# A change to a kernel

A Trainium2 kernel in raw Bass. Each change is traced through the code before it is run; then its result is given, and at the end why.

## The inputs

From the reference program:

~~~python
D_MODEL = 2048
BATCH = 1
SEQ = 512
DEPTH = 1
DEC_BATCH = 8
DEC_SEQ = 4
PAST_LEN = 4096
PAGE_SIZE = 128
HEAD_DIM = 128
N_META = 16
H_ATT = D_MODEL // 256
H_CONV = D_MODEL // 512
H_MLSTM = D_MODEL // 512
D_ATT = H_ATT * HEAD_DIM
D_CONV = H_CONV * HEAD_DIM
D_MLSTM = H_MLSTM * HEAD_DIM
D_MIX = D_ATT + D_CONV + D_MLSTM
CONV_WIDTH = 3
D_FF = 4 * D_MODEL
Q_BLOCK = 128
CHUNK = 128
D_IN = 3 * D_ATT + 3 * D_CONV + 4 * D_MLSTM + 2 * H_MLSTM
ALPHA = (2 * DEPTH) ** 0.25
BETA_INIT = (8 * DEPTH) ** -0.25
SB_SCALE = HEAD_DIM ** -0.5
SB_BIAS_INIT = -6.0
MLSTM_K_SCALE = HEAD_DIM ** -0.5
LN_EPS = 1e-5
RMS_EPS = 1e-6
kernel_name = 'hymba_sb_conv_mlstm_step'
_drawn_inputs = setup_inputs
def setup_inputs(seed: int = 0) -> dict:
    key = jax.random.key(seed)
    ks = jax.random.split(key, 23)
    f32 = jnp.float32
    n_pages = PAST_LEN // PAGE_SIZE
    n_phys = (DEC_BATCH * n_pages * 5) // 4
    def nrm(k, shape, scale=1.0):
        return jax.random.normal(k, shape, f32) * scale
    page_table = jax.random.permutation(ks[4], n_phys)[: DEC_BATCH * n_pages]
    page_table = page_table.reshape(DEC_BATCH, n_pages).astype(jnp.int32)
    return {
        'x_prompt': nrm(ks[0], (BATCH, SEQ, D_MODEL)),
        'x_sample': nrm(ks[1], (DEC_BATCH, DEC_SEQ, D_MODEL)),
        'cache_k': nrm(ks[2], (DEPTH, n_phys, PAGE_SIZE, H_ATT, HEAD_DIM)),
        'cache_v': nrm(ks[3], (DEPTH, n_phys, PAGE_SIZE, H_ATT, HEAD_DIM)),
        'page_table': page_table,
        'state_conv': nrm(ks[5], (DEPTH, DEC_BATCH, CONV_WIDTH - 1, D_CONV)),
        'state_C': nrm(ks[6], (DEPTH, DEC_BATCH, H_MLSTM, HEAD_DIM, HEAD_DIM), 0.1),
        'state_n': nrm(ks[7], (DEPTH, DEC_BATCH, H_MLSTM, HEAD_DIM), 0.1),
        'state_m': nrm(ks[8], (DEPTH, DEC_BATCH, H_MLSTM)),
        'meta_tokens': nrm(ks[9], (N_META, D_MODEL)),
        'w_in': nrm(ks[10], (DEPTH, D_MODEL, D_IN), D_MODEL ** -0.5),
        'sb_bias': SB_BIAS_INIT + nrm(ks[22], (DEPTH, H_ATT), 0.1),
        'conv_w': nrm(ks[11], (DEPTH, CONV_WIDTH, D_CONV), CONV_WIDTH ** -0.5),
        'b_i': nrm(ks[12], (DEPTH, H_MLSTM), 0.1),
        'b_f': 3.0 + nrm(ks[13], (DEPTH, H_MLSTM), 0.5),
        'g_mix': 1.0 + nrm(ks[14], (DEPTH, D_MIX), 0.05),
        'w_out': nrm(ks[15], (DEPTH, D_MIX, D_MODEL), BETA_INIT * D_MIX ** -0.5),
        'ln1_g': 1.0 + nrm(ks[16], (DEPTH, D_MODEL), 0.05),
        'ln1_b': nrm(ks[17], (DEPTH, D_MODEL), 0.02),
        'w_up': nrm(ks[18], (DEPTH, D_MODEL, D_FF), D_MODEL ** -0.5),
        'w_down': nrm(ks[19], (DEPTH, D_FF, D_MODEL), BETA_INIT * D_FF ** -0.5),
        'ln2_g': 1.0 + nrm(ks[20], (DEPTH, D_MODEL), 0.05),
        'ln2_b': nrm(ks[21], (DEPTH, D_MODEL), 0.02),
    }
def setup_inputs(seed=0):
    import zlib
    import numpy as np
    out = dict(_drawn_inputs(seed))
    spreads = {}
    factors = {'ln1_b': 2.687, 'ln2_b': 2.772}
    for name, (base, spread) in spreads.items():
        noise = np.random.default_rng([zlib.crc32(name.encode()), seed]).standard_normal(out[name].shape)
        drawn = base * np.exp(spread * noise) if base else spread * noise
        out[name] = __import__('jax').numpy.asarray(drawn.astype(out[name].dtype))
    for name, factor in factors.items():
        out[name] = (out[name] * factor).astype(out[name].dtype)
    return out
~~~

## The kernel

This version passes the check below. Parts that the changes do not touch are left out, as marked.

~~~python
from contextlib import ExitStack
import concourse.bass as bass
from concourse import mybir
F32 = mybir.dt.float32
F32R = mybir.dt.float32r
I32 = mybir.dt.int32
ALU = mybir.AluOpType
ACT = mybir.ActivationFunctionType
P = 128
D = 2048
KT = D // P
KH = KT // 2
NMETA, SEQ = 16, 512
TP = NMETA + SEQ
NB, NQ = 8, 4
NS = NB * NQ
T = TP + NS
HALF = T // 2
NTT = 5
TAIL = T - 4 * P
TM = T - NMETA
HALF_M = TM // 2
TT = [(t * P, P if t < 4 else TAIL) for t in range(NTT)]
TTM = [(t * P, P if t < 4 else NS) for t in range(NTT)]
HA, HC, HM = 8, 4, 4
HD = 128
NPAGE, PAGE = 32, 128
DFF = 4 * D
SCALE = HD ** -0.5
# ... lines 30 to 34 left out
U_MQ, U_MK, U_MV, U_MO = (3 * HA + 3 * HC + i * HM for i in range(4))
U_GATE = U_MO + HM
COL_GATE = U_GATE * HD
class Chain:
    def __init__(self, eng, sem, base=0):
        self.eng, self.sem, self.base, self.n = eng, sem, base, 0
    def __call__(self, ins):
        self.n += 1
        ins.then_inc(self.sem, 1)
# ... lines 44 to 58 left out
NSTEP = 8
# ... lines 60 to 102 left out
def phase_project(nc, dram, keep):
    ident, qs, o_dec = (keep[x] for x in ("ident", "qs", "o_dec"))
    base = keep["base"]
    keep["prj_sems"] = []
    RAW, WH, STAGE = 3, 3, 3
    XT = 4 * NTT
    with ExitStack() as ctx:
        def sb(name, shape, dt=F32):
            return ctx.enter_context(nc.sbuf_tensor("prj_" + name, shape, dt))
        def sem(name):
            keep["prj_sems"].append(nc.alloc_semaphore("prj_" + name))
            return keep["prj_sems"][-1]
# ... lines 115 to 128 left out
        cols = keep["cols"]
        b_col, e_col = (cols[:, i * NTT * HM:(i + 1) * NTT * HM].rearrange("p (t m) -> p t m", t=NTT) for i in range(2))
        dec8, bias8 = cols[0:NB, 2 * NTT * HM:2 * NTT * HM + HM], cols[:, 2 * NTT * HM + HM:2 * NTT * HM + HM + HA]
# ... lines 132 to 137 left out
        prob, left = sb("prob", [P, 1024]), sb("left", [P, 1025])
# ... lines 139 to 145 left out
        G = ps("G", [P, 4, 512])
        S = ps("S", [P, 2, 512])
        O, X = ps("O", [P, 512]), ps("X", [P, 512])
# ... lines 149 to 184 left out
        def _(sp):
# ... lines 186 to 188 left out
            for t, (t0, r) in enumerate(TT):
# ... lines 190 to 194 left out
                else:
                    sp.dma_start(x_nat[4][0:NMETA, :], xp[SEQ - NMETA:SEQ, :]).then_inc(x_in[4], 16)
                    sp.dma_start(x_nat[4][NMETA:TAIL, :], xs).then_inc(x_in[4], 16)
            def load_v(m):
# ... lines 199 to 202 left out
                step, half = divmod(m, 2)
# ... lines 204 to 217 left out
            def load_heads():
                sp.wait_ge(kt_done, NB * NSTEP)
                sp.dma_start(bias8, every_partition(dram["sb_bias"], HA)).then_inc(att_in, 16)
                for h in range(2):
                    for j, u in enumerate((U_Q, U_K, U_V)):
                        is_stored(sp, u + h)
                        sp.dma_start(keep["heads"][h][j], dram["prj_scratch"][u + h]).then_inc(att_in, 16)
# ... lines 225 to 227 left out
            def spill_x(n):
                half, g = divmod(n, 4)
# ... lines 230 to 261 left out
        def _(po):
            G_ = nc.gpsimd
            G_.memset(ident[:, :], 0.0).then_inc(consts, 1)
# ... lines 265 to 273 left out
            for quarter in range(4):
                ins = G_.iota(lane[32 * quarter:32 * (quarter + 1), :], pattern=[[0, NB * NSTEP]], base=0, channel_multiplier=1)
            ins.then_inc(consts, 1)
# ... lines 277 to 280 left out
            G_.tensor_tensor(key_rows[:, :], page_of_row[:, :], lane[:, :], ALU.add).then_inc(consts, 1)
            po.wait_ge(consts, 5)
            with nc.allow_non_contiguous_dma("128 words"):
                bias = dram["sb_bias"]
# ... lines 285 to 300 left out
            mask_tail, mask_lt = keep["mask_tail"], keep["mask_lt"]
            same = mask_tail[:, 512:T].rearrange("p (g j) -> p g j", j=NQ)
            G_.memset(mask_tail, 1.0).then_inc(consts, 1)
            G_.memset(mask_lt, 1.0).then_inc(consts, 1)
# ... lines 305 to 311 left out
            G_.memset(mask_tail[0:NMETA, 512:TP], 1.0).then_inc(consts, 1)
# ... lines 313 to 320 left out
        def _(pe):
            mm, tr = nc.tensor.matmul, nc.tensor.transpose
# ... lines 323 to 336 left out
            def product_of(n, u, j, nk, width, k0, first, end):
# ... lines 338 to 340 left out
                for half in range(2):
                    cols = half_columns(u, half)
# ... lines 343 to 392 left out
            def turn(b, half):
                pe.wait_ge(a_done, b + 1)
                if b + half > 0:
                    pe.wait_ge(aT_done, 2 * b + half)
# ... lines 397 to 400 left out
                last.then_inc(aT_ps, 1)
# ... lines 402 to 407 left out
            def turn_gates():
# ... lines 409 to 414 left out
                tr(S[0:NB, 0, 32:32 + HM], small[:, 64:64 + NB], ident[0:HM, 0:HM]).then_inc(gate_ps, 1)
# ... lines 416 to 433 left out
        def _(ac):
# ... lines 435 to 450 left out
            def evac(u):
# ... lines 452 to 463 left out
                if U_MO <= u < U_GATE:
                    ins = A(out, banks, ACT.Sigmoid)
                else:
                    ins = A(out, banks, ACT.Copy, scale=(SCALE if U_MK <= u < U_MV else 1.0))
                ins.then_inc(evac_done, 1)
# ... lines 469 to 472 left out
            def queries(b):
# ... lines 474 to 478 left out
                for quarter in range(4):
                    for db in range(4):
# ... lines 481 to 483 left out
                        ins = A(out, qs[32 * db:32 * (db + 1), :, NQ * b:NQ * (b + 1)].rearrange("p (j g) q -> p j g q", g=2), ACT.Copy)
                ins.then_inc(q_done, 1)
            def probabilities(b, half):
                ac.wait_ge(qk_done, NSTEP * b + 4 * half + 4)
                if b == 0 and half == 0:
                    ac.wait_ge(small_in, 16 * 8 * NJ)
                if b > 0 and half == 0:
                    ac.wait_ge(aT_ps, 2 * b)
                A(prob[:, 512 * half:512 * (half + 1)].rearrange("p (s i r) -> p s r i", s=4, r=NR),
                  S[:, half, :].rearrange("p (s r i) -> p s r i", s=4, r=NR), ACT.Sigmoid, bias=brow[:, 0:1], scale=SCALE).then_inc(p_done, 1)
            def weights(b, half):
                ac.wait_ge(aT_ps, 2 * b + half + 1)
                if b > 0 and half == 0:
                    ac.wait_ge(av_done, 2 * NSTEP * b)
                A(aT[:, 4 * half:4 * half + 4, :, :, :].rearrange("p s j w c -> p (s j w c)"), X[:, :], ACT.Copy).then_inc(aT_done, 1)
# ... lines 499 to 504 left out
            for k in range(-QCHUNK, NSLOT):
# ... lines 506 to 531 left out
                if k == TAIL_SLOT + 3:
# ... lines 533 to 535 left out
                    A(x1, lf, ACT.Ln, bias=1.0).then_inc(gate_act, 1)
# ... lines 537 to 543 left out
        def _(dv):
# ... lines 545 to 568 left out
            def kept(b, half):
                dv.wait_ge(p_done, 2 * b + half + 1)
# ... lines 571 to 582 left out
            def take_output(b):
                dv.wait_ge(oT_ps, b + 1)
                for g in range(2):
                    src = X[:, g * HD:(g + 1) * HD].rearrange("p (j c) -> p j c", j=NJ)[:, :, NQ * g:NQ * (g + 1)]
                    ins = V.tensor_copy(o_dec[:, g:HA:2, NQ * b:NQ * (b + 1)], src)
                ins.then_inc(o_taken, 1)
# ... lines 589 to 591 left out
            def gates_before_log():
# ... lines 593 to 596 left out
                V.memset(cols[:, 0:2 * NTT * HM + HM], 0.0)
                step(V.memset(m_run, 1.0))
            def gates_scanned():
# ... lines 600 to 602 left out
                step(V.tensor_tensor_scan(cf, m_run, lf, 0.0, ALU.mult, ALU.add))
                V.tensor_copy(x1, ig)
                V.tensor_copy(f, lf)
                step(V.tensor_tensor(seg_tmp, seg(lf), m0, ALU.add))
                V.scalar_tensor_tensor(x1[:, 0:1], lf[:, 0:1], 0.0, ig[:, 0:1], ALU.add, ALU.max)
# ... lines 608 to 610 left out
                step(V.tensor_tensor_scan(m_run, f, x1, 0.0, ALU.add, ALU.max))
# ... lines 612 to 615 left out
                for q in range(NQ):
                    ins = V.tensor_tensor(f[:, q:NS:NQ], seg(fade, q), m0, ALU.add)
                ins.then_inc(gate_dve, 1)
            def gate_columns():
                dv.wait_ge(gate_ps, 1)
                for n, out in enumerate((b_col, e_col)):
                    V.tensor_copy(out[:, 0:4, :], S[:, 0, 64 * n:64 * n + 4 * HM].rearrange("p (t m) -> p t m", t=4))
                    V.tensor_copy(out[0:TAIL, 4, :], S[0:TAIL, 0, 64 * n + 4 * HM:64 * n + 5 * HM])
                V.tensor_copy(dec8, S[0:NB, 0, 32:32 + HM])
            for k in range(-QCHUNK, NSLOT):
# ... lines 626 to 635 left out
                if s == 5 and 0 <= b < NB:
                    kept(b, 0)
# ... lines 638 to 644 left out
def phase_mix(nc, dram, keep, rest):
    ident, ones, o_dec, g_mix, hT = keep["ident"], keep["ones"], keep["o_dec"], keep["g_mix"], keep["hT"]
    w_raw, wh0, wl0 = rest["raw"], rest["wh0"], rest["wl0"]
    prj = dram["prj_scratch"]
    with ExitStack() as ctx:
        def sb(name, shape, dt=F32):
            return ctx.enter_context(nc.sbuf_tensor("mix_" + name, shape, dt))
        def sem(name):
            return ctx.enter_context(nc.semaphore("mix_" + name))
        def ps(name, shape):
            return ctx.enter_context(nc.psum_tensor("mix_" + name, shape, F32))
        att = [[sb(f"att{s}{j}", [P, T]) for j in range(3)] for s in range(2)]
        heads = keep["heads"] + [att[h % 2] for h in range(2, HA)]
        cnv = [[sb(f"cnv{s}{j}", [P, T]) for j in range(3)] for s in range(2)]
        mls = [[sb(f"mls{s}{j}", [P, T]) for j in range(4)] for s in range(2)]
# ... lines 660 to 667 stand in the diff
        mask_tail, mask_lt = keep["mask_tail"], keep["mask_lt"]
        mask_le, mask_tail_le = sb("mask_le", [P, P]), sb("mask_tail_le", [TAIL, TAIL])
        tn = sb("tn", [TAIL, HA])
# ... lines 671 to 676 stand in the diff
        n0nat = sb("n0nat", [NB, HM, HD])
        n0T = sb("n0T", [P, HM, NB])
        csT = sb("csT", [P, HC, 2 * NB])
        cstate = sb("cstate", [2 * NB, HC * HD])
        sext = sb("sext", [P, NB * (2 + NQ)])
        uext, y = sb("uext", [P, T]), sb("y", [P, T])
        qsc = sb("qsc", [P, NB, TAIL])
# ... lines 684 to 686 left out
        wide = [TP, TP - P, TP - 2 * P, TP - 3 * P, TAIL]
        first = [sum(wide[0:k]) for k in range(NTT)]
        w_all = [shared[:, i * sum(wide):(i + 1) * sum(wide)] for i in range(2)]
        ws_all = shared[:, 2 * sum(wide):3 * sum(wide)]
# ... lines 691 to 695 left out
        vws = sb("vws", [TAIL, NB, HD])
# ... lines 697 to 699 left out
        sd, rs = [mls[0][0][:, 0:HALF_M], keep["sd_late"]], mls[0][1][:, 0:HALF_M]
# ... lines 701 to 704 left out
        G = [ps(f"G{i}", [P, 2, 512]) for i in range(2)]
        B4, B5, B6, B7 = (ps(f"B{i}", [P, 512]) for i in range(4, 8))
        S45 = [B4, B5]
        AT = [G[0][:, i, :] for i in range(2)]
        KV = [G[1][:, i, :] for i in range(2)]
        N = [G[0][:, t // 3, t % 3 * (HD + 1):(t % 3 + 1) * (HD + 1)] for t in range(NTT)]
        H4 = G[0][:, 1, 2 * (HD + 1):2 * (HD + 1) + TAIL]
        SCORE = [B4[:, 0:512], B6[:, 0:wide[1]], B4[:, 0:wide[2]], B5[:, 0:wide[3]], B5[:, 64:64 + TAIL]]
# ... lines 713 to 717 left out
        (small_in, state_in, consts, w_in, state_ps, state_taken, cols_taken, rows_in, kvT_done, kv_act, s_done, p_done, a_done,
         aT_ps, aT_done, o_ps, o_free, tail_done, dve, act, pool, cnew_ps, cout_done, conv_done,
         c0_ps, c0_copied, sml_ps, w_done, qsc_done, num_ps, den_done, hn_done, h_ps, h_done, vw_done,
         cp_ps, cs_ps, head_done, e_arg, e_done, m_out, sq_done, sq_ps, sd_done, rs_done, bc_ps,
         norm_done, w_hi0) = (sem(x) for x in (
             "small_in state_in consts w_in state_ps state_taken cols_taken rows_in kvT_done kv_act s_done p_done a_done "
             "aT_ps aT_done o_ps o_free tail_done dve act pool cnew_ps cout_done conv_done "
# ... lines 725 to 730 left out
        nc.clear_and_free_semaphores(keep["prj_sems"])
        block = ctx.enter_context(nc.Block(no_gpsimd_drain=True))
        HALVES = [slice(0, HALF_M), slice(HALF_M, TM)]
        ORDER = (4, 3, 2, 1, 0)
        ML_ORDER = (0, 4, 1, 2, 3)
        ITEMS = NTT * HA
# ... lines 737 to 782 left out
        def _(pe):
            mm, tr = nc.tensor.matmul, nc.tensor.transpose
            def turn_states():
                pe.wait_ge(state_in, 32)
                for c in range(HC):
                    tr(B7[:, 128 + c * 2 * NB:128 + (c + 1) * 2 * NB], cstate[:, c * P:(c + 1) * P], ident[0:2 * NB, 0:2 * NB])
                for m in range(HM):
                    last = tr(B7[:, 192 + m * NB:192 + (m + 1) * NB], n0nat[:, m, :], ident[0:NB, 0:NB])
                last.then_inc(state_ps, 1)
            def natural(v_T, k_T, v_bank, k_bank, tails):
                for t in range(4):
                    tr(v_bank[:, t * P:(t + 1) * P], v_T[:, t * P:(t + 1) * P], ident[:, :])
                for n, src in enumerate((v_T, k_T)):
                    tr(tails[0:TAIL, n * P:(n + 1) * P], src[:, 4 * P:T], ident[:, :])
                for t in range(4):
                    last = tr(k_bank[:, t * P:(t + 1) * P], k_T[:, t * P:(t + 1) * P], ident[:, :])
                last.then_inc(kvT_done, 1)
            def scores(i):
                h, n = divmod(i, NTT)
                t = ORDER[n]
                q_T, k_T, v_T = heads[h]
                if n == 0:
                    if h >= 2:
# ... lines 806 to 814 stand in the diff
                    last = mm(S45[(t + 1) % 2][:, 0:w], q_T[:, t * P:w], k_T[:, 0:w], start=True, stop=True)
                last.then_inc(s_done, 1)
            def turn(i):
                h, n = divmod(i, NTT)
                t = ORDER[n]
                r = TT[t][1]
                pe.wait_ge(a_done, i + 1)
                if i >= 2:
                    pe.wait_ge(aT_done, i - 1)
                if n == 0:
                    pe.wait_ge(kv_act, h + 1)
# ... lines 826 to 832 stand in the diff
                t = ORDER[n]
                r = TT[t][1]
                pe.wait_ge(aT_done, i + 1)
                if n == 0:
                    pe.wait_ge(kv_act, h + 1)
                if n == 1 and h > 0:
                    pe.wait_ge(o_free, h)
                elif n == 1:
                    pe.wait_ge(state_taken, 1)
                out = B6[:, 256:256 + TAIL] if t == 4 else B7[:, t * P:(t + 1) * P]
                for k in range(t + 1):
                    kr = TT[k][1]
                    aT = attnT4[0:kr, k, :] if t == 4 else attnT[n % 2][0:kr, k, :]
                    last = mm(out, kvn[h % 2][0:kr, 0, k, :], aT, start=(k == 0), stop=(k == t))
                last.then_inc(o_ps, 1)
            for i in range(ITEMS + 3):
                h, n = divmod(i, NTT)
                if i < ITEMS:
# ... lines 851 to 853 left out
                if 0 <= i - 2 < ITEMS:
                    turn(i - 2)
                if i < ITEMS and n == 0:
                    q_T, k_T, v_T = heads[h]
                    if h > 0:
                        pe.wait_ge(tail_done, h)
                    natural(v_T, k_T, KV[0], KV[1], B6)
# ... lines 861 to 864 left out
            def begin(m):
                q_T, k_T, v_T, o_T = mls[m % 2]
# ... lines 867 to 869 left out
                natural(v_T, k_T, KV[0], KV[1], B6)
            def similar(m, k):
                q_T, k_T, v_T, o_T = mls[m % 2]
                k0, kr = TT[k]
                if k == 0:
                    mm(SCORE[0], k_T[:, 0:P], q_T[:, 0:512], start=True, stop=True)
                    return mm(B5[:, 0:NMETA], k_T[:, 0:P], q_T[:, 512:TP], start=True, stop=True)
                end = T if k == 4 else TP
                return mm(SCORE[k][0:kr, :], k_T[:, k0:k0 + kr], q_T[:, k0:end], start=True, stop=True)
            def turn_state(m):
                pe.wait_ge(kv_act, HA + m + 1)
                pe.wait_ge(c0_in[m % 2], 16 * (m // 2 + 1))
                for b in range(NB):
                    last = tr(KV[b // 4][:, b % 4 * P:(b % 4 + 1) * P], c0[m % 2][:, b, :], ident[:, :])
                last.then_inc(c0_ps, 1)
            def gather(m):
# ... lines 886 to 889 left out
                for t, (t0, r) in enumerate(TT):
# ... lines 891 to 894 left out
                    else:
                        mm(N[4][0:TAIL, :], ws[4][0:TAIL, :], v[0:TAIL, 4, :], start=True, stop=False)
# ... lines 897 to 909 left out
            def update_prompt(m):
# ... lines 911 to 913 left out
                for k in range(NTT):
                    kr = NMETA if k == 4 else P
                    mm(B7[:, 0:P], vwp[0:kr, k, :], k_nat[0:kr, k, :], start=(k == 0), stop=(k == 4))
                for k in range(NTT):
                    kr = NMETA if k == 4 else P
# ... lines 919 to 922 left out
            def update_samples(m):
                k_nat = kn[m % 2]
                for b in range(NB):
                    last = mm(G[0][:, b // 4, b % 4 * P:(b % 4 + 1) * P], vws[:, b, :], k_nat[0:TAIL, 4, :],
# ... lines 927 to 963 left out
            for c in range(HC):
                last = tr(B4[0:2 + 2 * NB, c * P:(c + 1) * P], cnew[:, c, :], ident[:, :])
# ... lines 966 to 977 left out
        def _(ac):
            A = nc.scalar.activation
            step = Chain(ac, act)
            def sigmoid(i):
                h, n = divmod(i, NTT)
                t = ORDER[n]
                r = TT[t][1]
                w = T if t == 4 else (t + 1) * P
# ... lines 986 to 998 stand in the diff
                t = ORDER[n]
                r = TT[t][1]
                bank = AT[i % 2]
                ac.wait_ge(aT_ps, i + 1)
                if t == 4:
                    if h > 0:
                        ac.wait_ge(o_ps, NTT * (h - 1) + 1)
                    A(attnT4[:, 0:4, :], bank[:, 0:4 * r].rearrange("p (k r) -> p k r", k=4), ACT.Copy)
                    A(attnT4[0:r, 4, :], bank[0:r, 4 * r:5 * r], ACT.Copy).then_inc(aT_done, 1)
                else:
                    if i >= 3:
                        ac.wait_ge(o_ps, i - 1 if n >= 3 else i - 2)
                    A(attnT[n % 2][:, 0:t + 1, :], bank[:, 0:(t + 1) * P].rearrange("p (k r) -> p k r", k=t + 1),
                      ACT.Copy).then_inc(aT_done, 1)
            A(ident_r[:, :], ident[:, :], ACT.Copy)
            ac.wait_ge(cols_taken, 1)
            for i in range(ITEMS + 3):
                h, n = divmod(i, NTT)
                if i < ITEMS:
                    sigmoid(i)
                if 0 <= i - 2 < ITEMS:
                    copy_aT(i - 2)
                if i < ITEMS and n == 0:
# ... lines 1022 to 1028 left out
                    A(out[0:TAIL, :, 4, :], B6[0:TAIL, 0:2 * HD].rearrange("p (n d) -> p n d", n=2), ACT.Copy).then_inc(kv_act, 1)
# ... lines 1030 to 1038 left out
            for m in range(HM):
# ... lines 1040 to 1046 left out
                A(v[0:TAIL, 4, 0:HD], B6[0:TAIL, 0:HD], ACT.Copy)
                A(k_nat[:, 0:4, :], KV[1][:, :].rearrange("p (t d) -> p t d", t=4), ACT.Copy)
                A(k_nat[0:TAIL, 4, :], B6[0:TAIL, HD:2 * HD], ACT.Copy).then_inc(kv_act, 1)
                for n, k in enumerate(ML_ORDER):
                    kr = TT[k][1]
                    ac.wait_ge(e_arg, NTT * m + n + 1)
                    A(wm[k][0:kr, :], wm[k][0:kr, :], ACT.Exp).then_inc(e_done, 1)
# ... lines 1054 to 1070 left out
                for n in range(2):
                    ins = A(c0T[:, 4 * n:4 * n + 4, 0:HD], KV[n].rearrange("p (b v) -> p b v", b=4), ACT.Copy)
                ins.then_inc(c0_copied, 1)
# ... lines 1074 to 1080 left out
                for k in range(NTT):
                    kr = NMETA if k == 4 else P
                    last_col = TP - 1 - TT[k][0]
                    A(vwp[0:kr, k, :], v[0:kr, k, 0:HD], ACT.Copy, scale=wm[k][0:kr, last_col:last_col + 1])
                for b in range(NB):
                    col = NMETA + NQ * b + NQ - 1
                    ins = A(vws[:, b, :], v[0:TAIL, 4, 0:HD], ACT.Copy, scale=wm[4][0:TAIL, col:col + 1])
                ins.then_inc(vw_done, 1)
# ... lines 1089 to 1098 left out
                for t, (t0, r) in enumerate(TT):
                    ins = A(hn[0:r, t, :], N[t][0:r, 0:HD], ACT.Copy, scale=inv[0:r, t:t + 1])
                ins.then_inc(hn_done, 1)
            ac.wait_ge(h_done, HM)
            square(KT - 1)
            ac.wait_ge(sq_ps, KT // 4)
            for c in range(2):
                A(sd[c], G[1][:, c, 0:HALF_M], ACT.Sqrt, scale=1.0 / HD, bias=eps[:, 0:1]).then_inc(sd_done, 1)
            ac.wait_ge(rs_done, 1)
            A(rs_hi[:, :], rs, ACT.Copy).then_inc(sd_done, 1)
            ac.wait_ge(cnew_ps, 1)
            A(cout[:, :], B4[0:2 + 2 * NB, :], ACT.Copy).then_inc(cout_done, 1)
        @block.vector
# ... lines 1112 to 1118 stand in the diff
                V.memset(vn[i][:, :, HD:HD + 1], 1.0)
            step(V.memset(left[:, 0:1], 1.0))
            def stick(i):
                h, n = divmod(i, NTT)
# ... lines 1123 to 1141 stand in the diff
                if i < ITEMS:
                    stick(i)
                if i == 0:
                    dv.wait_ge(state_ps, 1)
                    V.tensor_copy(csT[:, :, :], B7[:, 128:128 + HC * 2 * NB].rearrange("p (c n) -> p c n", c=HC))
                    V.tensor_copy(n0T[:, :, :], B7[:, 192:192 + HM * NB].rearrange("p (m b) -> p m b", m=HM)).then_inc(state_taken, 1)
                if n == 3 and h < HA:
                    dv.wait_ge(o_ps, NTT * h + 1)
                    step(V.tensor_tensor(own[:, :], o_dec[:, h, :], B6[:, 320:320 + NS], ALU.mult))
                    V.tensor_copy(hT[:, h, 512:TP], B6[:, 256:256 + NMETA])
                    V.tensor_tensor(hT[:, h, TP:T], own[:, :], B6[:, 256 + NMETA:256 + TAIL], ALU.add).then_inc(tail_done, 1)
            us = sext[:, :].rearrange("p (b j) -> p b j", b=NB)
            step(V.memset(uext[:, 0:2], 0.0))
            def convolve(c):
# ... lines 1156 to 1164 left out
                for j in range(3):
# ... lines 1166 to 1169 left out
                    else:
                        V.scalar_tensor_tensor(y[:, 0:TP], uext[:, j:j + TP], tap, y[:, 0:TP], ALU.mult, ALU.add)
                        step(V.scalar_tensor_tensor(ys, us[:, :, j:j + NQ], tap, ys, ALU.mult, ALU.add))
                V.tensor_tensor(hT[:, HA + c, :], bc[:, :], y[:, :], ALU.mult).then_inc(conv_done, 1)
            def arguments(m):
                for n, k in enumerate(ML_ORDER):
                    k0, kr = TT[k]
                    end = T if k == 4 else TP
                    V.tensor_scalar(w[m % 2][k][0:kr, :], m_row[0:kr, m, k0:end], b_col[0:kr, k, m:m + 1], 0.0, ALU.add, ALU.min)\
                        .then_inc(e_arg, 1)
            def weights(m, n):
                k = ML_ORDER[n]
                k0, kr = TT[k]
                wk, out = w[m % 2][k], ws[k]
                dv.wait_ge(e_done, NTT * m + n + 1)
                if k == 4:
                    step(V.tensor_tensor(wk[0:kr, :], wk[0:kr, :], mask_tail_le[:, :], ALU.mult))
# ... lines 1187 to 1189 left out
                if k == 0:
                    V.tensor_tensor(out[:, 0:512], wk[:, 0:512], SCORE[0], ALU.mult)
                    ins = V.tensor_tensor(out[:, 512:TP], wk[:, 512:TP], B5[:, 0:NMETA], ALU.mult)
                else:
                    ins = V.tensor_tensor(out[0:kr, :], wk[0:kr, :], SCORE[k][0:kr, :], ALU.mult)
                ins.then_inc(w_done, 1)
            def old_state(m):
                q_T = mls[m % 2][0]
                dv.wait_ge(mls_in[m % 2], 64 * (m // 2 + 1))
                diag = qsc[:, 0, NMETA:NMETA + NQ]
                diag = bass.AP(diag.tensor, diag.offset, [diag.ap[0], [TAIL + NQ, NB], [1, NQ]])
                V.tensor_tensor(diag, q_T[:, TP:T].rearrange("p (b q) -> p b q", b=NB),
                                sbc[:, m, :].rearrange("p (b q) -> p b q", b=NB), ALU.mult)
                V.tensor_copy(c0T[:, :, HD], n0T[:, m, :]).then_inc(qsc_done, 1)
            def denominators(m):
# ... lines 1205 to 1207 left out
                step(V.tensor_copy(dens[0:TAIL, 4:5], N[4][0:TAIL, HD:HD + 1]))
# ... lines 1209 to 1211 left out
                step(V.tensor_tensor(dens[0:TAIL, 4:5], dens[0:TAIL, 4:5], e_col[0:TAIL, 4, m:m + 1], ALU.max))
# ... lines 1213 to 1218 left out
            def update_prompt(m):
# ... lines 1220 to 1224 left out
                V.scalar_tensor_tensor(nsm[:, :], n0nat[:, m, :], dec8[:, m:m + 1], B7[0:NB, 2 * P:3 * P], ALU.mult, ALU.add)
            def update_samples(m):
                dv.wait_ge(cs_ps, m + 1)
                state = c0[m % 2]
                for b in range(NB):
                    last = NQ * b + NQ - 1
                    ins = V.scalar_tensor_tensor(state[:, b, :], state[:, b, :], sbc[:, m, last:last + 1],
                                                 G[0][:, b // 4, b % 4 * P:(b % 4 + 1) * P], ALU.mult, ALU.add)
                ins.then_inc(head_done, 1)
            dv.wait_ge(consts, 1)
# ... lines 1235 to 1240 stand in the diff
                weights(m, 0)
                weights(m, 1)
                if m > 0:
                    update_prompt(m - 1)
                    update_samples(m - 1)
                weights(m, 2)
                weights(m, 3)
# ... lines 1248 to 1268 left out
        def _(po):
            G_ = nc.gpsimd
# ... lines 1271 to 1273 left out
            step(G_.affine_select(out=same, in_=same, compare_op=ALU.is_ge, fill=0.0, base=0,
                                  pattern=[[-NQ, TAIL // NQ], [0, NQ]], channel_multiplier=1))
            step(G_.affine_select(out=same, in_=same, compare_op=ALU.is_ge, fill=0.0, base=NQ - 1,
                                  pattern=[[NQ, TAIL // NQ], [0, NQ]], channel_multiplier=-1))
            step(G_.memset(mask_tail_le[0:NMETA, 0:NMETA], 1.0))
            step(G_.affine_select(out=mask_tail_le[:, :], in_=mask_tail_le[:, :], compare_op=ALU.is_ge, fill=0.0, base=0,
                                  pattern=[[1, TAIL]], channel_multiplier=-1))
# ... lines 1281 to 1294 left out
            for h in range(HA):
                po.wait_ge(kv_act, h + 1)
                for n, name in ((1, "k"), (0, "v")):
# ... lines 1298 to 1301 left out
                    po.dma_start(sample[:, :, h, :].rearrange("b q d -> (b q) d"), src[NMETA:TAIL, n, 4, :]).then_inc(kv_out[h % 2], 16)
# ... lines 1303 to 1330 left out
def phase_out(nc, dram, keep, big):
# ... lines 1332 to 1334 left out
    with ExitStack() as ctx:
        def sb(name, shape, dt=F32):
            return ctx.enter_context(nc.sbuf_tensor("out_" + name, shape, dt))
# ... lines 1338 to 1353 left out
        ident, g_mix, sd_late = keep["ident"], keep["g_mix"], keep["sd_late"]
        G = big["G"]
# ... lines 1356 to 1397 left out
        def _(po):
            G_ = nc.gpsimd
            G_.memset(eps[:, 1:2], LN_EPS).then_inc(consts, 1)
            for c, cols in enumerate(HALVES):
                for n in range(KT - 1):
# ... lines 1403 to 1405 left out
                    if n == 0:
                        ins = G_.tensor_copy(total[:, cols], y[:, 0, cols])
                    else:
                        po.wait_ge(total_done, (KT - 1) * c + n)
                        ins = G_.tensor_tensor(total[:, cols], total[:, cols], y[:, n, cols], ALU.add)
                    ins.then_inc(total_done, 1)
# ... lines 1412 to 1485 left out
        def _(ac):
# ... lines 1487 to 1505 left out
            def deviation(c):
                ac.wait_ge(stat_done, 4 * c + 5)
                A(rs[:, HALVES[c]], rs[:, HALVES[c]], ACT.Sqrt, bias=eps[:, 1:2]).then_inc(sd1_done, 1)
            def scale(k, c):
                x = y[:, k, HALVES[c]]
                ac.wait_ge(mul_done, KT * c + k + 1)
                A(x, x, ACT.Identity, scale=vecs[:, 0, k:k + 1], bias=vecs[:, 1, k:k + 1]).then_inc(x1_done, 1)
# ... lines 1513 to 1556 left out
        def _(dv):
# ... lines 1558 to 1569 left out
            def residual(j):
# ... lines 1571 to 1575 left out
                V.scalar_tensor_tensor(out, xr[j % 2][:, 1, :], ALPHA, out, ALU.mult, ALU.add).then_inc(y_done, 1)
            def from_centre(n, c):
# ... lines 1578 to 1581 left out
                V.tensor_tensor(out[:, HALVES[c]], y[:, n, HALVES[c]], centre[:, HALVES[c]], ALU.add).then_inc(c_done, 1)
            def accumulate(n, c):
                dv.wait_ge(c2_done, KT * c + n + 1)
                if n > 0:
                    dv.wait_ge(acc_done, (KT - 1) * c + n)
                    V.tensor_tensor(squares[:, HALVES[c]], squares[:, HALVES[c]], sq[n % 4][:, HALVES[c]], ALU.add).then_inc(acc_done, 1)
# ... lines 1588 to 1604 left out
            def subtract_mean(k, c):
                x = y[:, k, HALVES[c]]
                V.tensor_tensor(x, x, shift[:, HALVES[c]], ALU.add).then_inc(sub_done, 1)
# ... lines 1608 to 1670 left out
CH = 6
# ... lines 1672 to 1675 left out
def phase_ff(nc, dram, keep, big):
    xh, xl, raw, ring_h, ring_l, y, G = (big[x] for x in ("xh", "xl", "raw", "ring_h", "ring_l", "y", "G"))
    ident, base, region = keep["ident"], keep["base"], big["at"]
# ... lines 1679 to 1690 left out
    with ExitStack() as ctx:
# ... lines 1692 to 1732 left out
        X = [[G[2 * i + d // 2][:, d % 2, :] for d in range(DOWN)] for i in range(2)]
# ... lines 1734 to 1810 left out
        def _(sp):
# ... lines 1812 to 1820 left out
            def load_role(g, role):
# ... lines 1822 to 1825 left out
                k0, cols = 1 + CH * chunk, slice((2 * p + role // 2) * P, (2 * p + role // 2 + 1) * P)
                landed, to = five_full[five_at(g, role)[0]], weights_of(g, role)
                if in_halves(g, role):
                    for i in range(2):
                        sp.dma_start(to[:, :, P * i:P * (i + 1)], w_pairs[:, role % 2, k0 + i:k0 + CH:2, cols]).then_inc(landed, 16)
                else:
                    sp.dma_start(to.rearrange("p a (b n) -> p (a b) n", n=P), w_pairs[:, role % 2, k0:k0 + CH, cols]).then_inc(landed, 16)
# ... lines 1833 to 1956 left out
        def _(pe):
# ... lines 1958 to 2037 left out
            def down_last(base):
# ... lines 2039 to 2041 left out
                for t in range(NT):
                    if t >= 2:
                        pe.wait_ge(end_act, ACT_AT[f"norm {t - 2}"])
                    for d in range(DOWN):
                        if t == 0:
                            pe.wait_ge(lo_done, base + d + 1)
                        if t == 1 and d == 3:
                            pe.wait_ge(end_dve, DVE_AT["scale s"])
                        w_hi, w_lo = (flat(x).rearrange("p (k n) -> p k n", k=FB) for x in slots[d])
                        bank = X[t % 2][d]
# ... lines 2052 to 2072 left out
        def _(ac):
# ... lines 2074 to 2117 left out
            def copy(out, bank, g, n):
                ac.wait_ge(up_done, product_at(g, n))
                A(out, bank, ACT.Copy).then_inc(copied, 1)
# ... lines 2121 to 2175 left out
            A(ident_a, ident[:, :], ACT.Copy, scale=ALPHA).then_inc(end_act, 1)
            ac.wait_ge(end_pool, POOL_AT["part_sum"])
            some = part_sum[:, 64:96]
            A(select.rearrange("p (a n) -> p a n", a=4), bass.AP(some.tensor, some.offset, [some.ap[0], [0, 4], some.ap[1]]),
              ACT.Copy, scale=0.25).then_inc(end_act, 1)
            ac.wait_ge(sample_ps, PE_AT["rows"])
            A(rows, SAMPLE, ACT.Copy).then_inc(end_act, 1)
            def deviation(t):
                ac.wait_ge(end_dve, DVE_AT[f"moments {t}"])
                s = 4 * (t % 2)
                A(mv[:, s + 2:s + 3], mv[:, s + 1:s + 2], ACT.Sqrt, bias=eps).then_inc(end_act, 1)
            def normalise(t):
                ac.wait_ge(end_dve, DVE_AT[f"scale {t}"])
# ... lines 2189 to 2194 left out
            A(mv_s[:, 4:5], MEAN[:, 1:2], ACT.Sqrt, bias=eps).then_inc(end_act, 1)
            deviation(0)
            ac.wait_ge(end_dve, DVE_AT["scale s"])
            A(out_s, rows, ACT.Identity, scale=mv_s[:, 4:5], bias=mv_s[:, 5:6]).then_inc(end_act, 1)
# ... lines 2199 to 2203 left out
            ac.wait_ge(end_dve, DVE_AT["scale 3"])
            for d, cols in enumerate(QUARTERS):
                A(out[3][:, cols], X[1][d], ACT.Identity, scale=mv[:, 6:7], bias=mv[:, 7:8]).then_inc(end_act, 1)
        @block.vector
        def _(dv):
# ... lines 2209 to 2214 left out
            def add_first(t):
                dv.wait_ge(down_ps, t + 1)
                out = two(y[:, first_tile(t), :])
                V.scalar_tensor_tensor(out, G[2 + t % 2][:, :, 0:HALF_M], 1.0 / ALPHA, out, ALU.mult, ALU.add).then_inc(y_done, 1)
            def combine(out, in0, in1, op):
                V.tensor_tensor(out, in0, in1, op).then_inc(sum_done, 1)
            def accumulate(out, in1):
                V.tensor_tensor(out, out, in1, ALU.add).then_inc(added, 1)
# ... lines 2223 to 2330 left out
            def to_y(out, src):
                V.scalar_tensor_tensor(out, src, 1.0 / ALPHA, out, ALU.mult, ALU.add).then_inc(y_done, 1)
# ... lines 2333 to 2337 left out
            for v in range(NVISIT):
                g = NUP + v
                p, banks = v % NPAIR, banks_of(g)
                left, right = 2 * p, 2 * p + 1
# ... lines 2342 to 2379 left out
            def statistics(t, banks):
                for d in banks:
                    dv.wait_ge(down_ps, KT + DOWN * t + d + 1)
                    ins = V.bn_stats(stats[:, d, :], X[t % 2][d])
# ... lines 2384 to 2387 left out
            def scale(t):
# ... lines 2389 to 2403 left out
            V.scalar_tensor_tensor(mv_s[:, 3:4], mv_s[:, 2:3], mv_s[:, 2:3], mv_s[:, 1:2], ALU.mult, ALU.add).then_inc(end_dve, 1)
# ... lines 2405 to 2414 left out
            V.tensor_tensor(out_s, out_s, offset_s, ALU.add).then_inc(end_dve, 1)
# ... lines 2416 to 2425 left out
            for d, cols in enumerate(QUARTERS):
                dv.wait_ge(end_act, ACT_AT[f"norm 3.{d}"])
                V.tensor_tensor(out[3][:, cols], out[3][:, cols], gain[:, cols], ALU.mult).then_inc(end_dve, 1)
                if d % 2 == 1:
                    dv.wait_ge(end_dve, DVE_AT[f"gain 3.{d}"])
                    V.tensor_tensor(out[3][:, cols], out[3][:, cols], offset[:, cols], ALU.add).then_inc(end_dve, 1)
        @block.gpsimd
        def _(po):
            G_ = nc.gpsimd
# ... lines 2435 to 2450 left out
            for i in range(2):
                G_.tensor_tensor(part_sum[:, NS * i:NS * (i + 1)], ident[:, 2 * NS * i:2 * NS * i + NS], ident[:, 2 * NS * i + NS:2 * NS * (i + 1)],
                                 ALU.add).then_inc(end_pool, 1)
            po.wait_ge(end_pool, POOL_AT["half 1"])
            G_.tensor_tensor(part_sum[:, 2 * NS:3 * NS], part_sum[:, 0:NS], part_sum[:, NS:2 * NS], ALU.add).then_inc(end_pool, 1)
            po.wait_ge(small_in, 16 * 2 * (1 + DOWN))
            for t in range(NT - 1):
                po.wait_ge(end_dve, DVE_AT[f"gain {t}"])
                G_.tensor_tensor(out[t], out[t], offset, ALU.add).then_inc(end_pool, 1)
            for d in (0, 2):
                po.wait_ge(end_dve, DVE_AT[f"gain 3.{d}"])
                G_.tensor_tensor(out[3][:, QUARTERS[d]], out[3][:, QUARTERS[d]], offset[:, QUARTERS[d]], ALU.add).then_inc(end_pool, 1)
def phase_mlp(nc, dram, keep):
    with ExitStack() as ctx:
# ... lines 2465 to 2471 left out
        for n in ("xh", "xl"):
            big[n] = ctx.enter_context(nc.sbuf_tensor("big_" + n, [P, 4, KH, HALF_M], F32R))
        big["G"] = [ctx.enter_context(nc.psum_tensor(f"big_G{i}", [P, 2, 512], F32)) for i in range(4)]
# ... lines 2475 to 2484 left out
def program(nc, dram):
    with ExitStack() as ctx:
        def sb(name, shape, dt=F32):
            return ctx.enter_context(nc.sbuf_tensor(name, shape, dt))
# ... lines 2489 to 2494 left out
        keep = {
            "ident": sb("ident", [P, P]), "base": base, "small": small, "ones": small[:, 0:P], "hT": hT,
# ... lines 2497 to 2533 left out
~~~

## The check

Each version is built for the chip and then run in the instruction-level simulator with its race detector on. The run must end, and the outputs must be finite and agree with the reference within bounds. A version can fail by a data race, a semaphore race, a deadlock, NaN or inf, wrong values, a read of memory that it has not written, or a refusal by the build. The simulator fills memory that was never written with NaN and refuses most reads of bytes that still belong to an earlier tile.

## Change 1, to the kernel above

~~~diff
--- before.py
+++ after.py
@@ -660,8 +660,8 @@
         kvn = [sb(f"kvn{i}", [P, 2, NTT, HD]) for i in range(2)]
         shared = sb("shared", [P, 6 * T + 1 + 8 * P])
         prob = [shared[:, i * T:(i + 1) * T] for i in range(2)]
-        kept, left = shared[:, 2 * T:3 * T], shared[:, 3 * T:4 * T + 1]
-        attn = [shared[:, (4 + i) * T + 1:(5 + i) * T + 1] for i in range(2)]
+        left = shared[:, 3 * T:4 * T + 1]
+        attn = [shared[:, (4 + i) * T + 1:(5 + i) * T + 1] for i in range(2)] + [shared[:, 2 * T:3 * T]]
         attnT = [shared[:, 6 * T + 1 + 4 * P * i:6 * T + 1 + 4 * P * (i + 1)].rearrange("p (k n) -> p k n", k=4) for i in range(2)]
         attnT4 = sb("attnT4", [P, NTT, TAIL])
         own = sb("own", [P, NS])
@@ -671,6 +671,8 @@
         cols = sb("cols", [P, 2 * NTT * HM + HM + HA])
         b_col, e_col = (cols[:, i * NTT * HM:(i + 1) * NTT * HM].rearrange("p (t m) -> p t m", t=NTT) for i in range(2))
         dec8, bias8 = cols[0:NB, 2 * NTT * HM:2 * NTT * HM + HM], cols[:, 2 * NTT * HM + HM:2 * NTT * HM + HM + HA]
+        gap_col, bias_not = sb("gap_col", [TAIL, 1]), sb("bias_not", [P, HA])
+        bias_tail, bias_tail_not = sb("bias_tail", [TAIL, HA]), sb("bias_tail_not", [TAIL, HA])
         convw = sb("convw", [P, HC, 3])
         cnew = sb("cnew", [P, HC, 2 + 2 * NB])
         cout = sb("cout", [2 + 2 * NB, HC * HD])
@@ -806,9 +808,8 @@
                         pe.wait_ge(att_in[h % 2], 48 * (h // 2))
                     if i > 0:
                         pe.wait_ge(p_done, i)
-                    for half in range(2):
-                        last = mm(S45[half][0:TAIL, 0:HALF], q_T[:, 4 * P:T], k_T[:, half * HALF:(half + 1) * HALF],
-                                  start=True, stop=True)
+                    for bank, keys in ((S45[0], slice(0, 4 * P)), (S45[1], slice(4 * P, T))):
+                        last = mm(bank[0:TAIL, 0:keys.stop - keys.start], q_T[:, 4 * P:T], k_T[:, keys], start=True, stop=True)
                 else:
                     pe.wait_ge(p_done, i if n < 3 else i - 1)
                     w = (t + 1) * P
@@ -826,7 +827,7 @@
                     mm(B6[:, 320:320 + NS], along_row(tn[0:TAIL, h:h + 1], P), ident[0:TAIL, NMETA:TAIL], start=True, stop=True)
                 for k in range(t + 1):
                     kr = TT[k][1]
-                    last = tr(AT[i % 2][0:kr, k * r:(k + 1) * r], attn[i % 2][0:r, k * P:k * P + kr], ident[0:r, 0:r])
+                    last = tr(AT[i % 2][0:kr, k * r:(k + 1) * r], attn[i % 3][0:r, k * P:k * P + kr], ident[0:r, 0:r])
                 last.then_inc(aT_ps, 1)
             def weigh(i):
                 h, n = divmod(i, NTT)
@@ -986,13 +987,19 @@
                 ac.wait_ge(s_done, i + 1)
                 if i >= 2:
                     ac.wait_ge(a_done, i - 1)
-                bias = bias8[0:r, h:h + 1]
+                if i >= 3:
+                    ac.wait_ge(aT_ps, i - 2)
+                seen, kept = prob[i % 2][0:r, :], attn[i % 3][0:r, :]
                 if t == 4:
-                    for half in range(2):
-                        ins = A(prob[i % 2][0:r, half * HALF:(half + 1) * HALF], S45[half][0:r, 0:HALF], ACT.Sigmoid,
-                                bias=bias, scale=SCALE)
+                    bias, bias_off = bias_tail[:, h:h + 1], bias_tail_not[:, h:h + 1]
+                    A(seen[:, 4 * P:T], S45[1][0:r, 0:TAIL], ACT.Sigmoid, bias=bias8[0:r, h:h + 1], scale=SCALE)
+                    A(seen[:, 0:4 * P], S45[0][0:r, 0:4 * P], ACT.Sigmoid, bias=bias, scale=SCALE)
+                    ins = A(kept[:, 0:4 * P], S45[0][0:r, 0:4 * P], ACT.Sigmoid, bias=bias_off, scale=-SCALE)
                 else:
-                    ins = A(prob[i % 2][0:r, 0:w], S45[(t + 1) % 2][0:r, 0:w], ACT.Sigmoid, bias=bias, scale=SCALE)
+                    bank = S45[(t + 1) % 2]
+                    ins = A(seen[:, 0:w], bank[0:r, 0:w], ACT.Sigmoid, bias=bias8[0:r, h:h + 1], scale=SCALE)
+                    if w > P:
+                        ins = A(kept[:, 0:w - P], bank[0:r, 0:w - P], ACT.Sigmoid, bias=bias_not[0:r, h:h + 1], scale=-SCALE)
                 ins.then_inc(p_done, 1)
             def copy_aT(i):
                 h, n = divmod(i, NTT)
@@ -1112,7 +1119,11 @@
         def _(dv):
             V = nc.vector
             step = Chain(dv, dve)
-            V.tensor_copy(cols[:, :], keep["cols"]).then_inc(cols_taken, 1)
+            step(V.tensor_copy(cols[:, :], keep["cols"]))
+            V.tensor_scalar(bias_not[:, :], bias8, -1.0, None, ALU.mult)
+            step(V.tensor_scalar(gap_col[:, :], mask_tail[:, 0:1], 1e30, -1e30, ALU.mult, ALU.add))
+            step(V.tensor_scalar(bias_tail[:, :], bias8[0:TAIL, :], gap_col[:, :], None, ALU.add))
+            V.tensor_scalar(bias_tail_not[:, :], bias_tail[:, :], -1.0, None, ALU.mult).then_inc(cols_taken, 1)
             V.memset(qsc[:, :, :], 0.0)
             V.memset(dens[:, :], 1.0)
             for i in range(2):
@@ -1123,19 +1134,15 @@
                 t = ORDER[n]
                 r = TT[t][1]
                 w = T if t == 4 else (t + 1) * P
-                p, a = prob[i % 2][0:r, :], attn[i % 2][0:r, :]
+                p, a = prob[i % 2][0:r, :], attn[i % 3][0:r, :]
                 dv.wait_ge(p_done, i + 1)
-                if t == 4:
-                    step(V.tensor_tensor(p, p, mask_tail, ALU.mult))
-                else:
-                    step(V.tensor_tensor(p[:, w - P:w], p[:, w - P:w], mask_lt, ALU.mult))
-                step(V.tensor_scalar(kept[0:r, 0:w], p[:, 0:w], -1.0, 1.0, ALU.mult, ALU.add))
-                newest_first = kept[0:r, 0:w][:, ::-1]
+                own_keys = slice(4 * P, T) if t == 4 else slice(w - P, w)
+                step(V.tensor_tensor(p[:, own_keys], p[:, own_keys], mask_tail[:, own_keys] if t == 4 else mask_lt, ALU.mult))
+                step(V.tensor_scalar(a[:, own_keys], p[:, own_keys], -1.0, 1.0, ALU.mult, ALU.add))
+                newest_first = a[:, 0:w][:, ::-1]
                 step(V.tensor_tensor_scan(left[0:r, 1:w + 1], newest_first, newest_first, 1.0, ALU.mult, ALU.bypass))
                 if t == 4:
                     V.tensor_copy(tn[:, h:h + 1], left[0:r, T:T + 1])
-                if i >= 2:
-                    dv.wait_ge(aT_ps, i - 1)
                 V.tensor_tensor(a[:, 0:w], p[:, 0:w], left[0:r, 0:w][:, ::-1], ALU.mult).then_inc(a_done, 1)
             for i in range(ITEMS + 4):
                 h, n = divmod(i, NTT)
@@ -1235,6 +1242,8 @@
             dv.wait_ge(rows_in, 32 * HM)
             dv.wait_ge(small_in, 16 * (1 + HC))
             for m in range(HM):
+                if m == 0:
+                    dv.wait_ge(aT_ps, ITEMS - 1)
                 arguments(m)
                 if m > 0:
                     gate_head(m - 1)
~~~

### Trace

1. Hunks in order.
 - Buffers: `kept` goes and its bytes, `shared[:, 2T:3T]`, become `attn[2]`.
 - New SBUF tiles: `gap_col`, `bias_not`, `bias_tail`, `bias_tail_not`.
 - PE `scores` at t=4: splits keys 0:512 into `S45[0]` and 512:560 into `S45[1]`.
 - PE `turn`: reads `attn[i % 3]`.
 - ACT `sigmoid`: gains a wait on `aT_ps`, and writes both `prob` and most of `attn`.
 - DVE prologue: four small instructions before `cols_taken`.
 - DVE `stick`: masks only the own keys, scans from `a`, and loses its `aT_ps` wait.
 - DVE at m=0: gains `dv.wait_ge(aT_ps, ITEMS - 1)`.

2. Layout. T = 560. In `shared`, prob holds 0:1120, attn[2] 1120:1680, left 1680:2241, attn[0] 2241:2801, attn[1] 2801:3361, attnT 3361:4385. These are disjoint and the size is unchanged. The new tiles need about 100 bytes per partition; the total cannot be formed, and the growth is small.

3. PSUM at t=4. The first matmul writes `S45[0][0:48, 0:512]`, 512 fp32, exactly one bank. The second writes 48 columns of `S45[1]`. Each is its own start/stop group in its own bank. Both obey the 512-column limit that the Trainium skill's PSUM page gives.

4. Are the score banks free before PE rewrites them, now that ACT reads a bank up to twice per item? `p_done` rides on the last `ins`. The Trainium skill's PSUM page gives ACT a strict FIFO queue, and the shared final increment follows both reads.
 - n=1 (t=3, bank 0) waits `p_done >= i`, so all of item n=0 is read.
 - n=2 (bank 1) has the same wait.
 - n=3 (bank 0) waits i-1, which covers item n=1, the last user of bank 0.
 - n=4 (bank 1) waits i-1, which covers n=2.
 - The next n=0 waits `p_done >= i`, so both banks are free.
 No collision between PE and ACT is left by these waits.

5. Prologue. `step(V.tensor_copy(cols...))` precedes `bias_not` and `gap_col`. The part of Chain that waits is left out, but its name and counter match its use for dependent pairs throughout. `gap_col` is stepped before `bias_tail` reads it as a [48,1] pointer scalar, and `bias_tail` is stepped before `bias_tail_not`. The last increments `cols_taken` once, so the threshold 1 now stands for all five. ACT's `ac.wait_ge(cols_taken, 1)` sits before its loop. `bias_not` has no step of its own but precedes the others on the in-order queue and a stepped instruction follows it.

6. Who writes `mask_tail` before the new early read? Pool writes it in the projection phase (`G_.memset(mask_tail, 1.0)` and selects). The mix phase starts after that block, and `keep["cols"]` is read at the same point. The end of that block is left out. The mix phase's Pool code shown works on `mask_tail_le`, a different tile.

7. Values of the gap. Where mask column 0 is 1, 1e30 - 1e30 = 0; where 0, -1e30. Can sample rows carry ones in columns 0:512? The mask lines that clear them are left out. But `tn` takes the product over all T keys and multiplies the cached output, newest first, so any visible prompt key in a sample row would be placed ahead of the cached keys. Sample rows therefore need zeros there, and prompt rows 512..527 need ones over all 512 older keys. One column represents both. Sigmoid at -1e30 is 0 and at +1e30 is 1; the bias stays below fp32's maximum, so no inf is formed in the affine. This equals masked p = 0, kept = 1.

8. Coverage of `a`. At t=3, ACT writes 0:384 with `scale=-SCALE`, bias `-bias`, that is 1 - p. DVE writes 384:512 after masking. At t=0, w = P, ACT writes none and DVE writes 0:128. At t=4, ACT writes 0:512 and DVE 512:560. `prob` at t=4 is 0:512 plus 512:560. No column goes unwritten before the scan. Masks slice to `mask_tail[:, 512:560]`, 48 wide, matching.

9. DVE dependences in `stick`: the mask product, `tensor_scalar` and scan are each stepped. The final in-place write to `a` follows the stepped scan. The write of `left` by item i's scan comes after stepped instructions behind item i-1's last read of it.

10. Removed wait: `dv.wait_ge(aT_ps, i - 1)` protected a two-slot `attn`. With three slots, item i reuses the slot of i-3. ACT waits `aT_ps >= i - 2`, which is turn(i-3) completed; at i=3 this is 1, at i=20 it is 18, at i=39 it is 37. DVE's writes come behind `p_done >= i + 1`, hence behind that wait. For `prob`, `a_done >= i - 1` still covers item i-2.

11. Does the new ACT wait close a cycle? sigmoid(i) needs turn(i-3), in PE trip i-1, ahead of scores(i). turn(i-3) needs `a_done >= i-2` and, through `aT_done >= i-4`, copy_aT(i-5), which ACT issues in trip i-3. At a head's start turn also needs `kv_act >= h+1`, given by ACT in the trip of that same item, three trips before. `natural` for head h needs `tail_done >= h` from DVE trip 5h-2, whose o_ps need is weigh(5h-5), fed by copy_aT in ACT trip 5h-3. All lie behind; no cycle.

12. Reuse by the mLSTM part. sum(wide) = 1392, so `w_all[0]` is 0:1392 and covers attn[2] columns 1120:1392. `arguments(0)` writes there from DVE while PE may still transpose attn[2]. The last attn[2] item is 38 (38 % 3 = 2). The wait `aT_ps >= 39` is turn(38) completed. Item 39 uses attn[0], 2241:2801, outside `w_all[0]`.

13. Is attn[0] of item 39 safe against `ws_all` (2784:4176) and `w_all[1]` (1392:2784)? `weights(0, 0)` waits `e_done >= 1`; ACT's first Exp comes after copy_aT(39), which waited `aT_ps >= 40`. `arguments(1)` comes after those weights on DVE. That closes both. The new DVE wait for 39 needs sticks and other DVE work already issued, and work of other engines that needs no `arguments(0)`.

14. Any hidden use of the removed name `kept` would fail the build; none is seen in the printed mix code, and the uses left out cannot be judged.

15. Weighing: no fault was found. The riskiest access is `arguments(0)` over attn[2], closed by `dv.wait_ge(aT_ps, ITEMS - 1)`; next is slot reuse by ACT, closed by `ac.wait_ge(aT_ps, i - 2)`. The forecast is that the version passes, with the ±1e30 bias and left-out alias lines as the remaining doubt.

Verdict before the run: it passes the check (chance of passing: 87 in 100).

### Result

The version passed the check. It also gave the right result on a Trainium2 chip.

## Why change 1 passed

A near version failed with a data race:

~~~text
RaceCondition: Single-core race (core 0)
WRITE(mix_shared) without proper synchronization with prior op READ(mix_shared) which is PE instruction #8708, but this WRITE is only synchronized with PE instructions through #8699.
Prior Instruction I-15425 :  PE Matmult out=[dt.float32@mix_G0_set+128:[[1024, 128], [1, 128]]] in=[dt.float32@ident_set:[[128, 128], [1, 128]], dt.float32@mix_shared_set+1248:[[4385, 128], [1, 128]]] start_tensor_calc=True stop_tensor_calc=True is_transpose=True tile_size=(128, 128) tile_position=(0, 0)  update:S[mix_aT_ps]++1
[cut]
~~~

From that version to this one:

~~~diff
--- before.py
+++ after.py
@@ -1243,4 +1243,6 @@
             dv.wait_ge(small_in, 16 * (1 + HC))
             for m in range(HM):
+                if m == 0:
+                    dv.wait_ge(aT_ps, ITEMS - 1)
                 arguments(m)
                 if m > 0:
~~~

The riskiest point was the hand-over of `shared` to the mLSTM part. Before change 1, columns 1120:1680 were `kept`, used by DVE alone. Change 1 makes them `attn[2]`, which PE also reads in `turn`. `w_all[0]` covers 0:1392, and `arguments(0)` on DVE writes into it.

The near version lacked `dv.wait_ge(aT_ps, ITEMS - 1)`. Its message names a PE transpose reading `mix_shared_set+1248`, that is 1120 + 128: `attn[2]`, k=1. Its output `mix_G0_set+128` is `AT[0]` at column 128, and it increments `aT_ps`. That is the last transpose of item 38 (38 % 3 = 2, 38 % 2 = 0, t=1), which brings `aT_ps` to 39. `ITEMS - 1` is 39, so the added wait covers that read.

The message does not name the writer. Likely it is `arguments(0)` at k=4, the second in `ML_ORDER`, at 1344:1392, overlapping the read of 1248:1376.

Item 39 uses `attn[0]` from 2241. DVE's later writes there come after `e_done`, which ACT raises only after `copy_aT(39)` has waited for `aT_ps` 40.

The rule, a write to reused bytes must be ordered after another engine's read, is in the message. The Trainium skill's overview page also calls unsynchronised concurrent access a hazard.

The trace in hindsight. Step 12 decided it: it found the overlap 1120:1392, picked item 38 and tied `aT_ps >= 39` to turn(38). The near version's message confirms that item and that increment. Steps 10, 11 and 13 recount correctly.

Step 9 says "final in-place write to `a`"; that instruction reads `p` and `left` and overwrites the scan's input `a`. The ordering it states still holds.

Steps 5, 6, 7 and 14 rested on left-out lines: the waiting part of `Chain`, the end of the projection block and the definition of `same`, the clearing of `mask_tail`, and other uses of `kept`. The pass settles these for the simulator. The correct chip result supports the mask values and the ±1e30 bias for this input.

To carry over. When a scratch slice used by one engine becomes a buffer that another engine reads, recount which later tiles alias it and check that their first writer waits for the last such read.
